# A change to a kernel

A Trainium2 kernel in raw Bass. Each change is traced through the code before it is run; then its result is given, and at the end why.

## The inputs

From the reference program:

~~~python
D_MODEL = 1024
BATCH = 1
SEQ = 512
DEPTH = 2
N_EVEN = (DEPTH + 1) // 2
N_ODD = DEPTH // 2
D_FF = 2816
GRID_W = 64
Q_BLOCK = 128
ROPE_THETA = 10000.0
EPS = 1e-6
MLA_HEADS = 8
MLA_Q_RANK = 256
MLA_KV_RANK = 128
MLA_NOPE = 64
MLA_ROPE = 32
MLA_V = 64
DIFF_HEADS = 8
DIFF_HEAD = 32
AB_SIZES = (MLA_Q_RANK, MLA_KV_RANK, MLA_ROPE,
            DIFF_HEADS * 2 * DIFF_HEAD, DIFF_HEADS * 2 * DIFF_HEAD, DIFF_HEADS * 2 * DIFF_HEAD)
AB_SPLITS = [int(v) for v in np.cumsum(AB_SIZES)[:-1]]
AB_IN = int(sum(AB_SIZES))
AB_CAT = MLA_HEADS * MLA_V + DIFF_HEADS * 2 * DIFF_HEAD
C_HEADS = 16
C_KV_HEADS = 4
C_GROUPS = C_HEADS // C_KV_HEADS
C_HEAD = 64
C_SIZES = (C_HEADS * C_HEAD, C_KV_HEADS * C_HEAD, C_KV_HEADS * C_HEAD)
C_SPLITS = [int(v) for v in np.cumsum(C_SIZES)[:-1]]
C_IN = int(sum(C_SIZES))
kernel_name = "hybrid_mla_diff_axialgqa_macaron"
~~~

The reference program's inputs, by name, type and shape:

~~~text
x: float32 [1, 512, 1024]
ffn1_norm: float32 [2, 1024]
ffn1_w_gate: float32 [2, 1024, 2816]
ffn1_w_up: float32 [2, 1024, 2816]
ffn1_w_down: float32 [2, 2816, 1024]
mix_norm: float32 [2, 1024]
ffn2_norm: float32 [2, 1024]
ffn2_w_gate: float32 [2, 1024, 2816]
ffn2_w_up: float32 [2, 1024, 2816]
ffn2_w_down: float32 [2, 2816, 1024]
ab_w_in: float32 [1, 1024, 1952]
mla_q_lora_norm: float32 [1, 256]
mla_w_uq: float32 [1, 256, 768]
mla_kv_lora_norm: float32 [1, 128]
mla_w_ukv: float32 [1, 128, 1024]
mla_q_norm: float32 [1, 96]
mla_k_norm: float32 [1, 96]
diff_q_norm: float32 [1, 32]
diff_k_norm: float32 [1, 32]
diff_lambda_q1: float32 [1, 32]
diff_lambda_k1: float32 [1, 32]
diff_lambda_q2: float32 [1, 32]
diff_lambda_k2: float32 [1, 32]
diff_subln: float32 [1, 64]
ab_w_out: float32 [1, 1024, 1024]
c_w_in: float32 [1, 1024, 1536]
c_q_norm: float32 [1, 64]
c_k_norm: float32 [1, 64]
c_w_out: float32 [1, 1024, 1024]
~~~

## The kernel

This version passes the check below. Parts that the changes do not touch are left out, as marked.

~~~python
import math
from contextlib import ExitStack
import numpy as np
import concourse.bass as bass
from concourse import mybir
P = 128
D_MODEL, SEQ, D_FF, GRID_W = 1024, 512, 2816, 64
THETA, EPS = 10000.0, 1e-6
KD = D_MODEL // P
FT = D_FF // P
TT = SEQ // P
MLA_H, NOPE, ROPE, V_D = 8, 64, 32, 64
QK_D = NOPE + ROPE
Q_RANK, KV_RANK = 256, 128
DIFF_H, DIFF_D = 8, 32
GQA_H, GQA_KV, GQA_D = 16, 4, 64
# ... lines 17 to 22 left out
AB_GROUPS, AB_W = 4, AB_TOK // 4
C_TOK = (GQA_H + 2 * GQA_KV) * GQA_D
C_GROUPS, C_W = 3, C_TOK // 3
# ... lines 26 to 46 left out
AX = mybir.AxisListType
# ... lines 48 to 55 left out
def adone(n):
    return n + 5
def afree(n, ring):
    return n + (5 - ring)
def build_kernel(nc, x_in, weights, gains, lat_gain, rot_in, head_gains, rot_c_in, head_gains_c,
                 lam_in, subln_in, out):
    with ExitStack() as ctx:
# ... lines 63 to 76 left out
        ident = sb("ident", [P, P])
# ... lines 78 to 87 left out
        p_buf, pT, qT, kT, negmax, rowsum, rinv, ratio = shared(
            ("p_buf", [P, 4, SEQ], F32), ("pT", [P, 2, SEQ], F32), ("qT", [P, 4, SEQ], F32R),
            ("kT", [P, 4, SEQ], F32R), ("negmax", [P, 160], F32),
            ("rowsum", [P, 160], F32), ("rinv", [P, 160], F32), ("ratio", [P, 32], F32))
        _, qT_mla, kT_mla = shared(("below_qT", [P, 6, SEQ], F32), ("qT_mla", [P, 4, SEQ], F32),
                                   ("kT_mla", [P, 4, SEQ], F32))
# ... lines 94 to 105 left out
        _, sq_room = shared(("below_oT_lo", [P, KD * SEQ], F32), ("sq_room", [P, 4, 1024], F32))
        _, qa, qd, ka, kd = shared(("below", [P, 2 * KD * SEQ + TT * (C_TOK + D_MODEL) + 2048], F32),
                                   ("qa", [P, SEQ], F32), ("qd", [P, SEQ], F32), ("ka", [P, SEQ], F32),
                                   ("kd", [P, SEQ], F32))
        h_hi = sb("h_hi", [P, FT, SEQ], F32R)
        h_lo = sb("h_lo", [P, FT, SEQ], F32R)
        bank = [ctx.enter_context(nc.psum_tensor(f"bank{b}", [P, 512], F32)) for b in range(8)]
# ... lines 113 to 115 left out
        s_b, pT_b, o_b, tr_b = bank[0:4], bank[4:6], bank[6], bank[7]
# ... lines 117 to 126 left out
        tables_made = sem("tables_made")
# ... lines 128 to 152 left out
        tok_act = sem("tok_act")
        tok_dve = sem("tok_dve")
# ... lines 155 to 158 left out
        hs_ready = sem("hs_ready")
        q_step = sem("q_step")
        q_prep = sem("q_prep")
        k_step = sem("k_step")
        k_prep = sem("k_prep")
        pads_zero = sem("pads_zero")
        tr_done = sem("tr_done")
# ... lines 166 to 169 left out
        p_done = sem("p_done")
        r_diff = sem("r_diff")
        ratio_done = sem("ratio_done")
        w_done = sem("w_done")
        pT_done = sem("pT_done")
# ... lines 175 to 187 left out
        tok = [slice(t * P, (t + 1) * P) for t in range(TT)]
# ... lines 189 to 194 left out
        ss_c = ss[:, 0:80].rearrange("p (t h) -> p t h", t=TT)
        ss_o = ss[:, 196:228].rearrange("p (t h) -> p t h", t=TT)
        qb, kb = (tmp[:, k:k + 2, :].rearrange("p a n -> p (a n)") for k in (0, 2))
# ... lines 198 to 201 left out
        def tables(src, specs):
            got, at = [], 0
# ... lines 204 to 209 left out
        class Diff:
            parts, heads, steps, q_steps = 2, 1, 4, 2
# ... lines 212 to 218 left out
        class Mla:
            parts, heads, steps, q_steps = 1, 1, 2, 1
# ... lines 221 to 225 left out
            def o_at(i, sub, a, t):
                return ab_o[:, t, bass.ds(i * (2 * V_D) + sub * V_D, V_D)]
        class Gqa:
            parts, heads, steps, q_steps = 1, 2, 4, 2
# ... lines 230 to 232 left out
            def v(i, sub, c):
                return c_tok[:, c, bass.ds(i * V_D + CV0, V_D)]
            @staticmethod
            def o_at(i, sub, a, t):
                return c_o[:, t, bass.ds(i * (4 * GQA_D) + (2 * sub + a) * GQA_D, V_D)]
# ... lines 238 to 258 stand in the diff
            return n * (cfg.steps - 1) + (cfg.T0 - cfg.H0 + k)
        def parts_of(cfg, keys):
            d = kd if keys else qd
            w = DIFF_D if cfg is Diff else GQA_D
            n_el = TT * GQA_D * (2 if cfg is Gqa and not keys else 1)
            full = d[:, 0:n_el].rearrange("p (g d) -> p g d", d=w)
            b_r = kb_r if keys else qb_r
            if cfg is Diff and not keys:
                parts = b_r.rearrange("p (g c h d) -> p g c h d", c=2, h=2, d=w)
                hi, lo = parts[:, :, :, 0, :], parts[:, :, :, 1, :]
            elif cfg is Diff:
                parts = b_r.rearrange("p (g h c d) -> p g h c d", c=2, h=2, d=w)
                hi, lo = parts[:, :, 0, :, :], parts[:, :, 1, :, :]
            elif keys:
                parts = b_r.rearrange("p (h g c d) -> p h g c d", c=2, h=2, d=w)
                hi, lo = parts[:, 0, :, :, :], parts[:, 1, :, :, :]
            else:
                parts = b_r.rearrange("p (g h d) -> p g h d", h=2, d=w)
                hi, lo = parts[:, :, 0, :], parts[:, :, 1, :]
            if len(hi.shape) == 4:
                full = full[:, :, None, :].to_broadcast(list(hi.shape))
            return full, hi, lo
        def parts_free(eng, cfg, keys, n):
            eng.wait_ge(tr_done, tr_step(cfg, n - 1, cfg.steps - 1 if keys else cfg.q_steps - 1))
            apart(eng)
        def prepare(eng, cfg, keys, i, sub, n, stages):
            a, b, c = (ka, kb, kc) if keys else (qa, qb, qc)
            d = kd if keys else qd
            step_sem, out_sem = (k_step, k_prep) if keys else (q_step, q_prep)
            steps = 2 if cfg is Mla else 4
# ... lines 289 to 356 left out
        EVERY = range(6)
        def heads(v, d):
# ... lines 359 to 363 left out
        c_sums = [[(heads(c_tok[:, :, CK0:CV0], GQA_D), ss_c[:, :, GQA_H:])]]
        c_sums += [[(heads(c_tok[:, t:t + 2, g * C_W:(g + 1) * C_W], GQA_D), ss_c[:, t:t + 2, g * 8:g * 8 + 8])
                    for t in (0, 2)] for g in range(2)]
        MLA_SUMS, DIFF_SUMS = len(mla_sums), len(mla_sums) + len(diff_sums)
        C_SUMS = [DIFF_SUMS, DIFF_SUMS + 1, DIFF_SUMS + 3, DIFF_SUMS + 5]
# ... lines 369 to 371 left out
        TABLES_AB, TABLES_C = 6, 2
        AB_COPIES, AB_TOKS = 2 * AB_GROUPS + 8, 3 * AB_GROUPS + 6 + 7
        @block.sync
        def _(sp):
# ... lines 376 to 380 left out
            for dst, src in ((rot, rot_in), (hg, head_gains), (lam_v, lam_in), (subln, subln_in)):
                sp.dma_start(dst[:], src).then_inc(consts_loaded, 16)
# ... lines 383 to 394 left out
        def _(pool):
# ... lines 396 to 399 left out
            def split_range(a, b):
                n = (b - a) // RING
                if n > 1:
                    with pool.Fori(0, n) as i:
# ... lines 404 to 408 left out
            pool.memset(ident[:], 0.0).then_inc(consts_made, 1)
            pool.wait_ge(consts_made, 1)
            pool.affine_select(out=ident[:], in_=ident[:], compare_op=ALU.not_equal, fill=1.0, base=0,
                               pattern=[[-1, P]], channel_multiplier=1).then_inc(consts_made, 1)
            pool.memset(ones_d[:], 1.0 / D_MODEL).then_inc(consts_made, 1)
# ... lines 414 to 436 stand in the diff
                pool.tensor_tensor(ab_tok[:, t, DQ0:DK0], od, od, ALU.mult).then_inc(sub_sq, 1)
# ... lines 438 to 444 stand in the diff
            def split_hi(a, i=0, step=0):
                s = a % RING
# ... lines 447 to 469 left out
            def out_chunks(q, u0, per):
                n = q + 1
                with act.Fori(0, KD // 4) as i:
                    for mm in range(4):
# ... lines 474 to 478 left out
                        act.activation(xg_hi[:, bass.ds(m, 1), :].rearrange("p a n -> p (a n)"),
                                       x[:, bass.ds(m, 1), :].rearrange("p a n -> p (a n)"), ACT.Copy,
                                       scale=gain[:, n, bass.ds(m, 1)]).then_inc(xg_hi_done, 1)
# ... lines 482 to 488 left out
            def copy_groups(u, toks, banks, dst, width, g):
                for t in (0, 2):
                    act.wait_ge(tok_done, toks + t + 1)
                    act.activation(dst[:, t, g * width:(g + 1) * width], banks[t][:, 0:width], ACT.Copy,
                                   scale=rstd_tok[:, t:t + 1]).then_inc(tok_act, 1)
            def head_squares(at, sums):
                for k, (src, _) in enumerate(sums):
                    if at + k >= 4:
                        act.wait_ge(hs_red, at + k - 3)
                    act.activation(squares(at + k, src), src, ACT.Square).then_inc(hs_sq, 1)
            def head_roots(at, views, d):
                act.wait_ge(hs_red, at)
# ... lines 501 to 509 stand in the diff
                    else:
                        dst = (qT[:, 2 * sub + k, :] if k < cfg.q_steps else
# ... lines 512 to 563 stand in the diff
                    act.activation(oT_hi[:, k, :], oT_b[k % 2][:], ACT.Copy, scale=scales[k]).then_inc(oT_hi_done, 1)
            act.wait_ge(gains_loaded, 16 * 2)
# ... lines 566 to 595 left out
            for o in range(16):
# ... lines 597 to 602 left out
                dst = (q_tok[:, t, half * 384:half * 384 + 384] if o < 8 else
# ... lines 604 to 606 left out
                act.activation(dst, bank[o % 8][:, 0:n_el], ACT.Copy, scale=r).then_inc(tok_act, 1)
            for g in range(1, AB_GROUPS):
                for k in range(4):
                    split_hi(u0 + AB_G1 + 4 * (g - 1) + k + LEAD)
                    if g == 3 and k == 0:
                        act.wait_ge(tok_dve, 14)
                        act.wait_ge(tok_act, 14)
                        head_squares(MLA_SUMS, diff_sums)
                    if g == 3 and k == 1:
                        head_roots(DIFF_SUMS, [ss[:, 68:196]], DIFF_D)
                if g == 1:
                    act.wait_ge(tok_dve, 10)
                    act.wait_ge(tok_act, 10)
                    head_squares(0, mla_sums)
                    act.wait_ge(hs_keys, 1)
# ... lines 622 to 629 stand in the diff
            transposed_out(0, [1.0] * 4 + [subln[:, 0:1]] * 4)
            out_chunks(1, AB_AT + AB_OUT, 1)
# ... lines 632 to 634 left out
            out_chunks(3, FFN_AT[2] + 2 * FT, DOWN_U)
            def group_squares(g):
# ... lines 637 to 645 stand in the diff
                for k in range(4):
                    split_hi(C_AT + 4 * g + k + LEAD)
                    if g == 2 and k == 0:
                        head_roots(C_SUMS[2], [ss_c[:, :, 0:8], ss_c[:, :, GQA_H:]], GQA_D)
                if g == 0:
                    token_stat(C_NORM)
                    act.wait_ge(rstd_ready, C_NORM + 1)
# ... lines 653 to 659 stand in the diff
            u0 = FFN_AT[3] + 2 * FT + LEAD
            loops = (N_UNITS - u0) // RING
            with act.Fori(0, loops) as i:
# ... lines 663 to 667 left out
        def _(dve):
            def at_chunk(buf, m):
                return buf[:, m, :] if isinstance(m, int) else buf[:, bass.ds(m, 1), :].rearrange("p a n -> p (a n)")
# ... lines 671 to 683 left out
            def ffn_tile(c, u0, n, j, jj):
                p = jj % 2
                first = jj < 2
# ... lines 687 to 732 left out
            def copy_groups(u, toks, banks, dst, width, g):
                for t in (1, 3):
# ... lines 735 to 738 left out
                    dve.tensor_scalar(dst[:, t, g * width:(g + 1) * width], banks[t][:, 0:width],
                                      rstd_tok[:, t:t + 1], None, ALU.mult).then_inc(tok_dve, 1)
            def head_sums(at, sums):
                for k, (src, dst) in enumerate(sums):
                    dve.wait_ge(hs_sq, at + k + 1)
                    dve.tensor_reduce(dst, squares(at + k, src), AX.X, ALU.add).then_inc(hs_red, 1)
            def head_inverse(k, views):
                dve.wait_ge(hs_std, k)
# ... lines 747 to 777 stand in the diff
                                             scalar=lam[:, 0:1], in1=rowsum[:, bass.ds(sat, 1)], op0=ALU.mult,
                                             op1=ALU.mult).then_inc(ratio_done, 1)
# ... lines 780 to 788 stand in the diff
                        dve.wait_ge(r_done, sat + (1 - Mla.S0))
# ... lines 790 to 833 stand in the diff
                    dve.scalar_tensor_tensor(out=oT_lo[:, k, :], in0=oT_b[k % 2][:], scalar=scales[k],
                                             in1=oT_hi[:, k, :].bitcast(F32), op0=ALU.mult,
# ... lines 836 to 844 left out
            for k, scale in enumerate((QK_D ** -0.5, 1.0, DIFF_D ** -0.5, 1.0)):
                seg = rot[:, 512 * k:512 * k + 512]
                dve.scalar_tensor_tensor(out=seg, in0=seg, scalar=scale, in1=hg[:, 512 * k:512 * k + 512],
                                         op0=ALU.mult, op1=ALU.mult).then_inc(tables_made, 1)
            dve.tensor_scalar(subln[:], subln[:], 1.0 - LAM_INIT, None, ALU.mult).then_inc(tables_made, 1)
            dve.tensor_tensor(lam_p[:], lam_v[:, 0:4:2, :], lam_v[:, 1:4:2, :], ALU.mult).then_inc(lam_step, 1)
            dve.wait_ge(lam_step, 1)
            dve.tensor_reduce(lam[:, 0:2], lam_p[:], AX.X, ALU.add).then_inc(lam_step, 1)
            dve.wait_ge(lam_exp, 1)
            dve.scalar_tensor_tensor(out=lam[:, 0:1], in0=lam[:, 3:4], scalar=-LAM_INIT, in1=lam[:, 2:3],
                                     op0=ALU.add, op1=ALU.subtract).then_inc(tables_made, 1)
# ... lines 856 to 877 left out
            for o in range(1, 16, 2):
# ... lines 879 to 883 left out
                dst = (q_tok[:, t, half * 384:half * 384 + 384] if o < 8 else
# ... lines 885 to 887 left out
                dve.tensor_scalar(dst, bank[o % 8][:, 0:n_el], r, None, ALU.mult).then_inc(tok_dve, 1)
            for g in range(1, AB_GROUPS):
                if g == 1:
                    head_sums(0, mla_sums)
                    dve.wait_ge(hs_red, MLA_SUMS)
                    dve.tensor_tensor(ss_k, ss_k, ss_kr[:, :, None].to_broadcast([P, TT, MLA_H]),
                                      ALU.add).then_inc(hs_keys, 1)
                    head_inverse(1, [ss[:, 0:64]])
# ... lines 896 to 910 stand in the diff
            for t in range(TT):
# ... lines 912 to 922 left out
            for k, scale in enumerate((GQA_D ** -0.5, 1.0)):
                cut = slice(1024 * k, 1024 + 512 * k)
                seg = rot_c[:, cut]
                dve.scalar_tensor_tensor(out=seg, in0=seg, scalar=scale, in1=hg[:, cut],
                                         op0=ALU.mult, op1=ALU.mult).then_inc(tables_made, 1)
            dve.wait_ge(tables_made, TABLES_AB + TABLES_C)
            for g in range(C_GROUPS):
                copy_groups(C_AT + 4 * g + 3, AB_TOKS + 3 * g, c_b[g % 2], c_tok, C_W, C_ORDER[g])
                if g < 2:
                    head_sums(C_SUMS[g], c_sums[g])
# ... lines 933 to 944 stand in the diff
            out_chunks(5, FFN_AT[3] + 2 * FT, DOWN_U, 0.5, last=True)
        @block.tensor
        def _(pe):
            def product(dst, a_hi, a_lo, b_hi, b_lo, start, stop):
                pe.matmul(dst, a_lo, b_hi, start=start, stop=False)
                pe.matmul(dst, a_hi, b_lo, start=False, stop=False)
                return pe.matmul(dst, a_hi, b_hi, start=False, stop=stop)
            def feature_unit(dst, u, s, in_hi, in_lo, k0, nk, start, stop, before=None):
                pe.wait_ge(lo_ready, u + 1)
                for r in range(nk):
                    if before is not None:
                        before(k0 + r)
                    c = slice(r * P, (r + 1) * P)
                    last = product(dst, w_hi[s][:, c], w_lo[s][:, c], in_hi[:, k0 + r, :], in_lo[:, k0 + r, :],
                                   start and r == 0, stop and r == nk - 1)
                last.then_inc(unit_used, 1)
# ... lines 961 to 994 left out
            def token_stat(n):
                pe.wait_ge(acc_done, KD * (n + 1))
                for t in range(TT):
                    last = pe.matmul(tok_stat_b[:, t:t + 1], acc[:, tok[t]], ones_d[:, 0:1], start=True, stop=True)
                last.then_inc(stat_done, 1)
            def token_group(u0, banks, width, n_unit=4, before=None):
                for kk in range(n_unit):
# ... lines 1002 to 1004 left out
                    if kk < n_unit - 1:
                        for r in range(2):
                            if before is not None:
                                before(2 * kk + r)
                            for t in range(TT):
                                w = slice(r * width, (r + 1) * width)
                                last = product(banks[t][:, 0:width], xg_hi[:, 2 * kk + r, tok[t]],
                                               xg_lo[:, 2 * kk + r, tok[t]], w_hi[s][:, w], w_lo[s][:, w],
                                               kk == 0 and r == 0, False)
                        last.then_inc(unit_used, 1)
                    else:
                        for t in range(TT):
                            for r in range(2):
                                if before is not None:
                                    before(2 * kk + r)
                                w = slice(r * width, (r + 1) * width)
                                last = product(banks[t][:, 0:width], xg_hi[:, 2 * kk + r, tok[t]],
# ... lines 1022 to 1030 stand in the diff
                    elif cfg is Gqa and buf is kb:
                        at = TT * k + t
# ... lines 1033 to 1110 stand in the diff
                    if o is ab_o and k == 4:
                        pe.wait_ge(sub_done, TT)
                    if k >= 2:
                        pe.wait_ge(oT_ready, base + k - 1)
                    for t in range(TT):
                        last = pe.transpose(oT_b[k % 2][:, tok[t]], o[:, t, k * P:(k + 1) * P], ident[:])
                    last.then_inc(oT_done, 1)
# ... lines 1118 to 1129 left out
            def copies_done(n):
                def wait():
                    pe.wait_ge(tok_act, n)
                    pe.wait_ge(tok_dve, n)
                return wait
# ... lines 1135 to 1147 left out
            for t in range(TT):
                last = pe.matmul(tok_stat_b[:, 2 * TT + t:2 * TT + t + 1], lat_sq[:, 2, tok[t]], ones_lat[:, 1:2],
# ... lines 1150 to 1153 left out
            for o in range(16):
# ... lines 1155 to 1159 left out
                if o == 4:
                    pe.wait_ge(tok_act, 2)
                    pe.wait_ge(tok_dve, 2)
                if o >= 8:
                    pe.wait_ge(tok_dve if o % 2 else tok_act, 2 + (o - 8) // 2 + 1)
                if o < 8:
                    for r in range(2):
                        w = slice(r * 384, (r + 1) * 384)
                        last = product(bank[o % 8][:, 0:384], lat_hi[:, r, tok[t]], lat_lo[:, r, tok[t]],
                                       w_hi[s][:, w], w_lo[s][:, w], r == 0, r == 1)
                else:
                    w = slice(half * 512, (half + 1) * 512)
                    last = product(bank[o % 8][:], lat_hi[:, 2, tok[t]], lat_lo[:, 2, tok[t]], w_hi[s][:, w],
                                   w_lo[s][:, w], True, True)
                last.then_inc(unit_used if o in (3, 7, 15) else tok_done, 1)
            for g in range(1, AB_GROUPS):
                pe.wait_ge(tok_act, 4 + 2 * g if g > 1 else 8)
                pe.wait_ge(tok_dve, 4 + 2 * g if g > 1 else 8)
                if g == 2:
                    pe.wait_ge(tok_act, 10)
                    pe.wait_ge(tok_dve, 10)
                if g == 3:
                    pe.wait_ge(tok_act, 12)
                    pe.wait_ge(tok_dve, 12)
# ... lines 1184 to 1192 stand in the diff
            down(1, 2)
            ffn(2)
            down(2, 3)
            for g in range(C_GROUPS):
                if g == 1:
                    pe.wait_ge(std_done, C_NORM + 1)
                if g == 2:
                    pe.wait_ge(tok_act, AB_COPIES + 2)
                    pe.wait_ge(tok_dve, AB_COPIES + 2)
                token_group(C_AT + 4 * g, c_b[g % 2], C_W,
                            before=xg_wait(C_NORM) if g == 0 else None)
# ... lines 1204 to 1210 stand in the diff
            down(3, 5)
def units_of(w):
# ... lines 1213 to 1228 left out
def rotary_tables():
# ... lines 1230 to 1233 left out
    parts = [mla_c, s32, mla_c, s32, two_c, two_s, two_c, two_s]
# ... lines 1235 to 1243 left out
def spread(g):
# ... lines 1245 to 1294 left out
~~~

## The check

Each version is built for the chip and then run in the instruction-level simulator with its race detector on. The run must end, and the outputs must be finite and agree with the reference within bounds. A version can fail by a data race, a semaphore race, a deadlock, NaN or inf, wrong values, a read of memory that it has not written, or a refusal by the build. The simulator fills memory that was never written with NaN and refuses most reads of bytes that still belong to an earlier tile. The race detector takes semaphore waits and drains, with what follows from them, as order. Queue order serves between TensorE's matmuls and transposes, except in the row-tile case below; on another engine it does not order a compute instruction's write after an earlier compute instruction's read, whatever the distance. It also counts as data races, when nothing orders them, two engines on one PSUM bank and 32-partition quadrant, reads included; two matmuls from different row tiles of one tiling mode into one bank and quadrant; and two Pool instructions in which different Q7 cores both read or both write the same 16 partitions, the cores being counted from each operand's start partition. A wait on an engine's compute instruction covers its earlier compute instructions. Most reads of SBUF or PSUM bytes last written under another tensor's name are refused, padding included.

## Change 1, to the kernel above

~~~diff
--- before.py
+++ after.py
@@ -238,21 +238,37 @@
         ITERS = 4
         def apart(eng):
             eng.sem_inc(waits_taken, 1)
-        def block_at(cfg, n, bl):
+        def block_at(pair, bl):
+            cfg, _, _, n = pair
             return n * (TT * cfg.heads) + (cfg.B0 + bl)
-        def score_at(cfg, n, bl, part):
+        def score_at(pair, bl, part):
+            cfg, _, _, n = pair
             return n * (TT * cfg.heads * cfg.parts) + (cfg.S0 + bl * cfg.parts + part)
-        def pair_at(i, sub, ahead):
-            return (i + (sub + ahead) // 2, (sub + ahead) % 2)
-        def each_pair(eng, body, peel=False):
-            if peel:
+        def blocks(pair):
+            return TT * pair[0].heads
+        def slot_of(pair, bl, part=0):
+            return bl % 4 if pair[0].parts == 1 else 2 * (bl % 2) + part
+        def neighbour(cfgs, pair, k):
+            cfg, i, sub, n = pair
+            if not isinstance(n, int):
+                return cfg, i + (sub + k) // 2, (sub + k) % 2, n + k
+            at = cfgs.index(cfg) * 2 * ITERS + n + k
+            if not 0 <= at < 2 * ITERS * len(cfgs):
+                return None
+            m = at % (2 * ITERS)
+            return cfgs[at // (2 * ITERS)], m // 2, m % 2, m
+        def each_pair(eng, cfgs, body):
+            def one(cfg, i, sub, n):
+                here = (cfg, i, sub, n)
+                body(here, lambda k: neighbour(cfgs, here, k))
+            for cfg in cfgs:
                 for sub in range(2):
-                    body(0, sub, sub, 2)
-            with eng.Fori(1 if peel else 0, ITERS - 1) as i:
+                    one(cfg, 0, sub, sub)
+                with eng.Fori(1, ITERS - 1) as i:
+                    for sub in range(2):
+                        one(cfg, i, sub, i * 2 + sub)
                 for sub in range(2):
-                    body(i, sub, i * 2 + sub, 2)
-            for sub in range(2):
-                body(ITERS - 1, sub, (ITERS - 1) * 2 + sub, 1 - sub)
+                    one(cfg, ITERS - 1, sub, (ITERS - 1) * 2 + sub)
         def tr_step(cfg, n, k):
             return n * cfg.steps + (4 + cfg.T0 + k + 1)
         def act_copied(cfg, n, k):
@@ -414,23 +430,27 @@
             pool.memset(ones_lat[:, 0:1], 1.0 / Q_RANK).then_inc(consts_made, 1)
             pool.memset(ones_lat[:, 1:2], 1.0 / KV_RANK).then_inc(consts_made, 1)
             pool.memset(eps[:], EPS).then_inc(consts_made, 1)
-            def all_keys(cfg, first=0, end=ITERS):
-                with pool.Fori(first, end) as i:
+            def pair_prep(cfg, i, sub, n):
+                if cfg is Diff:
+                    for stages in (range(4), (5,)):
+                        prepare(pool, cfg, False, i, sub, n, stages)
+                        prepare(pool, cfg, True, i, sub, n, stages)
+                else:
+                    prepare(pool, cfg, True, i, sub, n, EVERY)
+            def all_preps(cfg, first=0):
+                with pool.Fori(first, ITERS) as i:
                     for sub in range(2):
-                        n = i * 2 + sub
-                        if cfg is Diff:
-                            for stages in (range(4), (5,)):
-                                prepare(pool, cfg, False, i, sub, n, stages)
-                                prepare(pool, cfg, True, i, sub, n, stages)
-                        else:
-                            prepare(pool, cfg, True, i, sub, n, EVERY)
+                        pair_prep(cfg, i, sub, i * 2 + sub)
             split_range(0, AB_AT + AB_OUT + LEAD)
             pool.wait_ge(tables_made, TABLES_AB)
             pool.wait_ge(hs_ready, 2)
-            all_keys(Diff)
+            pool.wait_ge(k_prep, 1)
+            for stages in (range(4), (5,)):
+                prepare(pool, Diff, True, 0, 1, 1, stages)
+            all_preps(Diff, 1)
             pool.wait_ge(tr_done, tr_step(Diff, 2 * ITERS - 1, 3))
             pool.memset(kb[:, 0:SEQ].rearrange("p (t d) -> p t d", t=TT)[:, :, QK_D:P], 0.0).then_inc(pads_zero, 1)
-            all_keys(Mla)
+            all_preps(Mla)
             pool.wait_ge(o_out, adone(TT * DIFF_H - 1))
             for t in range(TT):
                 od = ab_o[:, t, MLA_H * V_D:]
@@ -438,7 +458,7 @@
             split_range(AB_AT + AB_OUT + LEAD, C_AT + C_OUT + LEAD)
             pool.wait_ge(tables_made, TABLES_AB + TABLES_C)
             pool.wait_ge(hs_ready, 3)
-            all_keys(Gqa)
+            all_preps(Gqa)
             split_range(C_AT + C_OUT + LEAD, N_UNITS)
         @block.scalar
         def _(act):
@@ -501,9 +521,9 @@
                 for v in views:
                     last = act.activation(v, v, ACT.Sqrt, scale=1.0 / d, bias=eps[:])
                 last.then_inc(hs_std, 1)
-            def attention(cfg, late=None):
-                nb = TT * cfg.heads
-                def copy_operand(n, sub, k):
+            def attention(cfgs, late=None):
+                def copy_operand(pair, k):
+                    cfg, _, sub, n = pair
                     act.wait_ge(tr_done, tr_step(cfg, n, k))
                     if cfg is Mla:
                         dst = qT_mla[:, 2 * sub, :]
@@ -512,52 +532,49 @@
                                kT[:, 2 * sub + k - cfg.q_steps, :])
                     act.activation(dst, tr_b[:], ACT.Copy).then_inc(tr_act, 1)
                 def hi_parts(n, keys):
-                    full, hi, _ = parts_of(cfg, keys)
+                    full, hi, _ = parts_of(Diff, keys)
                     step_sem = k_step if keys else q_step
                     act.wait_ge(step_sem, n * 4 + 3)
-                    parts_free(act, cfg, keys, n)
+                    parts_free(act, Diff, keys, n)
                     act.activation(hi, full, ACT.Copy).then_inc(step_sem, 1)
-                def exps(n, bl):
+                def exps(pair, bl):
+                    cfg, _, _, n = pair
                     for part in range(cfg.parts):
-                        sat = score_at(cfg, n, bl, part)
-                        slot = bl % 4 if cfg.parts == 1 else 2 * (bl % 2) + part
+                        sat, slot = score_at(pair, bl, part), slot_of(pair, bl, part)
                         act.wait_ge(max_done, sat + 1)
-                        act.wait_ge(pT_done, afree(block_at(cfg, n, bl), 4 // cfg.parts))
+                        ring = 2 if cfg is Mla and isinstance(n, int) and n == 0 else 4 // cfg.parts
+                        act.wait_ge(pT_done, afree(block_at(pair, bl), ring))
                         apart(act)
                         act.activation(p_buf[:, slot, :], s_b[slot][:], ACT.Exp, bias=negmax[:, bass.ds(sat, 1)],
                                        accum_out=rowsum[:, bass.ds(sat, 1)]).then_inc(p_done, 1)
-                def copy_pT(n, bl):
-                    b = block_at(cfg, n, bl)
+                def copy_pT(pair, bl):
+                    b = block_at(pair, bl)
                     act.wait_ge(pT_done, adone(b))
                     act.wait_ge(o_done, afree(b, 2))
                     act.activation(pT[:, bl % 2, :], pT_b[bl % 2][:], ACT.Copy).then_inc(pT_ready, 1)
-                def pair(i, sub, n, ahead):
+                def work(pair, at):
+                    nb, nxt, after = blocks(pair), at(1), at(2)
                     for bl in range(nb):
                         if bl + 1 < nb:
-                            exps(n, bl + 1)
-                        elif ahead:
-                            exps(n + 1, 0)
-                        if bl == 0 and ahead:
-                            copy_operand(n + 1, 1 - sub, 0)
-                        if bl == 1 and ahead and cfg.steps == 4:
-                            copy_operand(n + 1, 1 - sub, 2)
-                        copy_pT(n, bl)
-                        if bl == 0 and ahead and cfg.steps == 4:
-                            copy_operand(n + 1, 1 - sub, 1)
-                        if cfg is Diff and ahead == 2 and bl in (1, 2):
-                            hi_parts(n + 2, keys=(bl == 2))
-                if cfg is Diff:
-                    hi_parts(0, False)
-                    hi_parts(0, True)
-                for k in range(cfg.steps - 1):
-                    copy_operand(0, 0, k)
-                exps(0, 0)
-                if cfg is Diff:
-                    hi_parts(1, False)
+                            exps(pair, bl + 1)
+                        elif nxt:
+                            exps(nxt, 0)
+                        if nxt and (bl == 0 or bl == 1 and nxt[0].steps == 4):
+                            copy_operand(nxt, 2 * bl)
+                        copy_pT(pair, bl)
+                        if nxt and bl == 0 and nxt[0].steps == 4:
+                            copy_operand(nxt, 1)
+                        if after and after[0] is Diff and bl in (1, 2):
+                            hi_parts(after[3], keys=(bl == 2))
+                        if late is not None:
+                            late(pair, bl)
+                first = (cfgs[0], 0, 0, 0)
+                for k in range(cfgs[0].steps - 1):
+                    copy_operand(first, k)
+                exps(first, 0)
+                if cfgs[0] is Diff:
                     hi_parts(1, True)
-                if late is not None:
-                    late()
-                each_pair(act, pair)
+                each_pair(act, cfgs, work)
             def transposed_out(base, scales):
                 for k in range(KD):
                     act.wait_ge(oT_done, base + k + 1)
@@ -622,8 +639,7 @@
                     head_roots(MLA_SUMS, [ss[:, 0:64]], QK_D)
                 copy_groups(u0 + AB_G1 + 4 * g - 1, 16 + 3 * (g - 1), bank[0:4] if g % 2 else bank[4:8],
                             ab_tok, AB_W, g)
-            attention(Diff)
-            attention(Mla)
+            attention([Diff, Mla])
             act.wait_ge(sub_sum, 1)
             act.activation(ss[:, 196:228], ss[:, 196:228], ACT.Sqrt, scale=1.0 / V_D,
                            bias=eps[:]).then_inc(sub_std, 1)
@@ -637,9 +653,15 @@
                 act.wait_ge(tok_dve, AB_COPIES + 2 * g + 2)
                 act.wait_ge(tok_act, AB_COPIES + 2 * g + 2)
                 head_squares(C_SUMS[g], c_sums[g])
-            def last_heads():
-                group_squares(2)
-                head_roots(C_SUMS[3], [ss_c[:, :, 8:GQA_H]], GQA_D)
+            def last_heads(pair, bl):
+                if isinstance(pair[3], int) and pair[3] == 0:
+                    if bl == 2:
+                        act.wait_ge(tok_dve, AB_COPIES + 6)
+                        act.wait_ge(tok_act, AB_COPIES + 6)
+                    if bl in (2, 4):
+                        head_squares(C_SUMS[2] + bl // 2 - 1, c_sums[2][bl // 2 - 1:bl // 2])
+                    if bl == 7:
+                        head_roots(C_SUMS[3], [ss_c[:, :, 8:GQA_H]], GQA_D)
             act.dma_start(rot_c[:], rot_c_in).then_inc(rot_c_loaded, 16)
             act.dma_start(hg[:, 0:1536], head_gains_c).then_inc(rot_c_loaded, 16)
             for g in range(C_GROUPS):
@@ -653,7 +675,7 @@
                 copy_groups(C_AT + 4 * g + 3, AB_TOKS + 3 * g, c_b[g % 2], c_tok, C_W, C_ORDER[g])
                 if g < 2:
                     group_squares(g)
-            attention(Gqa, late=last_heads)
+            attention([Gqa], late=last_heads)
             transposed_out(KD, [1.0] * KD)
             out_chunks(4, C_AT + C_OUT, 1)
             ffn(3)
@@ -747,31 +769,23 @@
                 for v in views:
                     last = dve.reciprocal(v, v)
                 last.then_inc(hs_ready, 1)
-            def first_queries(cfg):
-                if cfg is not Diff:
-                    prepare(dve, cfg, False, 0, 0, 0, EVERY)
-            def attention(cfg, late=None):
-                nb = TT * cfg.heads
-                def queries(i, sub, n, stages):
-                    if cfg is not Diff:
-                        prepare(dve, cfg, False, i, sub, n, stages)
-                spread_stages = {1: (0, 1), 2: (2,), 3: (3,)} if cfg is Mla else {b + 2: (b,) for b in EVERY}
-                def copy_operand(n, sub):
+            def attention(cfgs, late=None):
+                spread = {Mla: {1: (0, 1), 2: (2,), 3: (3,)}, Gqa: {b + 2: (b,) for b in EVERY}}
+                def copy_operand(pair):
+                    cfg, _, sub, n = pair
                     dve.wait_ge(tr_done, tr_step(cfg, n, cfg.steps - 1))
                     dst = kT_mla[:, 2 * sub, :] if cfg is Mla else kT[:, 2 * sub + 1, :]
                     dve.tensor_copy(dst, tr_b[:]).then_inc(tr_dve, 1)
-                def maxima(n, bl):
-                    for part in range(cfg.parts):
-                        sat = score_at(cfg, n, bl, part)
-                        slot = bl % 4 if cfg.parts == 1 else 2 * (bl % 2) + part
+                def maxima(pair, bl):
+                    for part in range(pair[0].parts):
+                        sat = score_at(pair, bl, part)
                         dve.wait_ge(s_done, sat + 1)
-                        dve.tensor_reduce(negmax[:, bass.ds(sat, 1)], s_b[slot][:], AX.X, ALU.max,
+                        dve.tensor_reduce(negmax[:, bass.ds(sat, 1)], s_b[slot_of(pair, bl, part)][:], AX.X, ALU.max,
                                           negate=True).then_inc(max_done, 1)
-                def combine(n, bl):
-                    sat = score_at(cfg, n, bl, 0)
-                    b = n * nb + bl
-                    p1, p2 = p_buf[:, 2 * (bl % 2), :], p_buf[:, 2 * (bl % 2) + 1, :]
-                    dve.wait_ge(p_done, adone(score_at(cfg, n, bl, 1)))
+                def combine(pair, bl):
+                    sat, b = score_at(pair, bl, 0), block_at(pair, bl)
+                    p1, p2 = (p_buf[:, slot_of(pair, bl, part), :] for part in range(2))
+                    dve.wait_ge(p_done, adone(score_at(pair, bl, 1)))
                     dve.reciprocal(rinv[:, bass.ds(sat, 2)], rowsum[:, bass.ds(sat, 2)]).then_inc(r_diff, 1)
                     dve.wait_ge(r_diff, b + 1)
                     dve.scalar_tensor_tensor(out=ratio[:, bass.ds(b, 1)], in0=rinv[:, bass.ds(sat + 1, 1)],
@@ -780,9 +794,9 @@
                     dve.wait_ge(ratio_done, b + 1)
                     dve.scalar_tensor_tensor(out=p1, in0=p2, scalar=ratio[:, bass.ds(b, 1)], in1=p1,
                                              op0=ALU.mult, op1=ALU.add).then_inc(w_done, 1)
-                def out_block(i, sub, n, bl):
-                    b = block_at(cfg, n, bl)
-                    sat = score_at(cfg, n, bl, 0)
+                def out_block(pair, bl):
+                    cfg, i, sub, n = pair
+                    b, sat = block_at(pair, bl), score_at(pair, bl, 0)
                     if cfg.parts == 1:
                         dve.wait_ge(p_done, adone(sat))
                         dve.reciprocal(rinv[:, bass.ds(sat, 1)], rowsum[:, bass.ds(sat, 1)]).then_inc(r_done, 1)
@@ -790,44 +804,52 @@
                     dve.wait_ge(o_done, adone(b))
                     dve.tensor_scalar(cfg.o_at(i, sub, bl // TT, bl % TT), o_b[:, 0:V_D],
                                       rinv[:, bass.ds(sat, 1)], None, ALU.mult).then_inc(o_out, 1)
-                def pair(i, sub, n, ahead):
+                def queries(pair, stages):
+                    cfg, i, sub, n = pair
+                    if cfg is Mla and isinstance(n, int) and n == 0 and 0 in stages:
+                        dve.wait_ge(tr_done, tr_step(Diff, 2 * ITERS - 1, 1))
+                        dve.memset(qb[:, 0:SEQ].rearrange("p (t d) -> p t d", t=TT)[:, :, QK_D:P],
+                                   0.0).then_inc(pads_zero, 1)
+                    prepare(dve, cfg, False, i, sub, n, stages)
+                def work(pair, at):
+                    cfg, nb, prev, nxt, after = pair[0], blocks(pair), at(-1), at(1), at(2)
                     for bl in range(nb):
-                        if cfg.parts == 2:
-                            combine(n, bl)
+                        if cfg is Diff:
+                            combine(pair, bl)
                             if bl > 1:
-                                out_block(i, sub, n, bl - 2)
-                            elif not (isinstance(n, int) and n == 0):
-                                out_block(*pair_at(i, sub, -1), n - 1, nb + bl - 2)
-                        if bl > 0:
-                            if bl + 2 < nb:
-                                maxima(n, bl + 2)
-                            elif ahead:
-                                maxima(n + 1, bl + 2 - nb)
-                        if bl == 1 and ahead:
-                            copy_operand(n + 1, 1 - sub)
-                        if cfg.parts == 1 and bl > 0:
-                            out_block(i, sub, n, bl - 1)
-                        if ahead == 2 and bl in spread_stages:
-                            queries(*pair_at(i, sub, 2), n + 2, spread_stages[bl])
-                        if bl == 0 and cfg is Mla and not ahead:
+                                out_block(pair, bl - 2)
+                            elif prev:
+                                out_block(prev, nb + bl - 2)
+                        elif bl == 0 and prev and prev[0] is Diff:
+                            out_block(prev, blocks(prev) - 2)
+                        if bl + 2 < nb:
+                            maxima(pair, bl + 2)
+                        elif nxt:
+                            maxima(nxt, bl + 2 - nb)
+                        if bl == 1 and nxt:
+                            copy_operand(nxt)
+                        if cfg is not Diff:
+                            if bl > 0:
+                                out_block(pair, bl - 1)
+                            elif prev:
+                                out_block(prev, blocks(prev) - 1)
+                        if after and after[0] in spread and bl in spread[after[0]]:
+                            queries(after, spread[after[0]][bl])
+                        if bl == 0 and cfg is Mla and not nxt:
                             dve.wait_ge(sub_sq, TT)
                             dve.tensor_reduce(ss_o, heads(ab_tok[:, :, DQ0:DK0], V_D), AX.X,
                                               ALU.add).then_inc(sub_sum, 1)
-                    if ahead:
-                        maxima(n + 1, 2)
-                    if cfg.parts == 1:
-                        out_block(i, sub, n, nb - 1)
-                    elif not ahead:
-                        out_block(i, sub, n, nb - 2)
-                        out_block(i, sub, n, nb - 1)
-                copy_operand(0, 0)
-                maxima(0, 0)
-                maxima(0, 1)
-                queries(0, 1, 1, EVERY)
-                maxima(0, 2)
-                if late is not None:
-                    late()
-                each_pair(dve, pair, peel=cfg.parts == 2)
+                        if late is not None:
+                            late(pair, bl)
+                    if not nxt:
+                        out_block(pair, nb - 1)
+                first = (cfgs[0], 0, 0, 0)
+                copy_operand(first)
+                maxima(first, 0)
+                prepare(dve, cfgs[0], False, 0, 1, 1, (4,))
+                maxima(first, 1)
+                prepare(dve, cfgs[0], False, 0, 1, 1, (5,))
+                each_pair(dve, cfgs, work)
             def transposed_out(base, scales):
                 for k in range(KD):
                     dve.wait_ge(oT_hi_done, base + k + 1)
@@ -896,15 +918,14 @@
                 if g == 3:
                     head_sums(MLA_SUMS, diff_sums)
                     head_inverse(2, [ss[:, 68:196]])
+                    dve.wait_ge(tables_made, TABLES_AB)
+                    dve.wait_ge(hs_ready, 2)
+                    prepare(dve, Diff, False, 0, 0, 0, EVERY)
+                    prepare(dve, Diff, True, 0, 0, 0, EVERY)
+                    prepare(dve, Diff, False, 0, 1, 1, range(4))
                 copy_groups(u0 + AB_G1 + 4 * g - 1, 16 + 3 * (g - 1), bank[0:4] if g % 2 else bank[4:8],
                             ab_tok, AB_W, g)
-            dve.wait_ge(tables_made, TABLES_AB)
-            dve.wait_ge(hs_ready, 2)
-            attention(Diff)
-            dve.wait_ge(tr_done, tr_step(Diff, 2 * ITERS - 1, 3))
-            dve.memset(qb[:, 0:SEQ].rearrange("p (t d) -> p t d", t=TT)[:, :, QK_D:P], 0.0).then_inc(pads_zero, 1)
-            first_queries(Mla)
-            attention(Mla)
+            attention([Diff, Mla])
             dve.wait_ge(sub_std, 1)
             dve.reciprocal(ss[:, 196:228], ss[:, 196:228]).then_inc(sub_inv, 1)
             dve.wait_ge(sub_inv, 1)
@@ -933,12 +954,16 @@
                 if g == 1:
                     head_inverse(3, [ss_c[:, :, 0:8], ss_c[:, :, GQA_H:]])
                     dve.wait_ge(hs_ready, 3)
-                    first_queries(Gqa)
-            def last_heads():
-                head_sums(C_SUMS[2], c_sums[2])
-                head_inverse(4, [ss_c[:, :, 8:GQA_H]])
-                dve.wait_ge(hs_ready, 4)
-            attention(Gqa, late=last_heads)
+                    prepare(dve, Gqa, False, 0, 0, 0, EVERY)
+                    prepare(dve, Gqa, False, 0, 1, 1, range(4))
+            def last_heads(pair, bl):
+                n = pair[3]
+                if isinstance(n, int) and n == 0 and bl in (3, 5):
+                    head_sums(C_SUMS[2] + bl // 2 - 1, c_sums[2][bl // 2 - 1:bl // 2])
+                if isinstance(n, int) and n == 1 and bl == 0:
+                    head_inverse(4, [ss_c[:, :, 8:GQA_H]])
+                    dve.wait_ge(hs_ready, 4)
+            attention([Gqa], late=last_heads)
             transposed_out(KD, [1.0] * KD)
             out_chunks(4, C_AT + C_OUT, 1, 1.0)
             ffn(3)
@@ -1022,9 +1047,8 @@
                                                xg_lo[:, 2 * kk + r, tok[t]], w_hi[s][:, w], w_lo[s][:, w],
                                                False, r == 1)
                             last.then_inc(tok_done if t < TT - 1 else unit_used, 1)
-            def attention(cfg, before_scores=None):
-                nb = TT * cfg.heads
-                def source(k, t):
+            def attention(cfgs, before_scores):
+                def source(cfg, k, t):
                     buf, k = (qb, k) if k < cfg.q_steps else (kb, k - cfg.q_steps)
                     if cfg is Mla:
                         at = t
@@ -1033,78 +1057,84 @@
                     else:
                         at = 2 * t + k
                     return buf[:, at * P:(at + 1) * P]
-                def transposes(n, k):
+                def transposes(pair, k):
+                    cfg, _, _, n = pair
                     if k in (0, cfg.q_steps):
                         pe.wait_ge(k_prep if k else q_prep, n + (cfg.H0 + 1))
+                    if cfg is Mla and isinstance(n, int) and n == 0 and k == 0:
+                        pe.wait_ge(pads_zero, 2)
                     if k > 0:
                         pe.wait_ge(tr_act, act_copied(cfg, n, k))
                     elif not (cfg is Diff and isinstance(n, int) and n == 0):
                         pe.wait_ge(tr_dve, n + cfg.H0)
                     for t in range(TT):
-                        last = pe.transpose(tr_b[:, tok[t]], source(k, t), ident[:])
+                        last = pe.transpose(tr_b[:, tok[t]], source(cfg, k, t), ident[:])
                     last.then_inc(tr_done, 1)
-                def scores(n, sub, bl):
+                def scores(pair, bl):
+                    cfg, _, sub, n = pair
                     if bl == 0:
                         pe.wait_ge(tr_act, act_copied(cfg, n, cfg.steps - 1))
                         pe.wait_ge(tr_dve, n + (cfg.H0 + 1))
                     for part in range(cfg.parts):
-                        sat = score_at(cfg, n, bl, part)
-                        slot = bl % 4 if cfg.parts == 1 else 2 * (bl % 2) + part
-                        a = 2 * sub + bl // TT + part
-                        q, t = qT[:, a, tok[bl % TT]], 2 * sub + part
+                        sat = score_at(pair, bl, part)
+                        dst = s_b[slot_of(pair, bl, part)][:]
+                        a, t = 2 * sub + bl // TT + part, 2 * sub + part
+                        q = qT[:, a, tok[bl % TT]]
                         pe.wait_ge(p_done, afree(sat, 4))
                         if cfg is Gqa:
-                            pe.matmul(s_b[slot][:], q, kT[:, t + 1, :], start=True, stop=False)
-                            last = pe.matmul(s_b[slot][:], q, kT[:, t, :], start=False, stop=True)
+                            pe.matmul(dst, q, kT[:, t + 1, :], start=True, stop=False)
+                            last = pe.matmul(dst, q, kT[:, t, :], start=False, stop=True)
                         elif cfg is Diff:
-                            last = pe.matmul(s_b[slot][:], q, kT[:, t, :], start=True, stop=True)
+                            last = pe.matmul(dst, q, kT[:, t, :], start=True, stop=True)
                         else:
-                            last = pe.matmul(s_b[slot][:], qT_mla[:, a, tok[bl % TT]], kT_mla[:, t, :],
+                            last = pe.matmul(dst, qT_mla[:, a, tok[bl % TT]], kT_mla[:, t, :],
                                              start=True, stop=True)
                         last.then_inc(s_done, 1)
-                def transpose_p(n, bl):
-                    b = block_at(cfg, n, bl)
-                    if cfg.parts == 2:
-                        pe.wait_ge(w_done, n * nb + (bl + 1))
+                def transpose_p(pair, bl):
+                    b = block_at(pair, bl)
+                    if pair[0] is Diff:
+                        pe.wait_ge(w_done, b + 1)
                     else:
-                        pe.wait_ge(p_done, adone(score_at(cfg, n, bl, 0)))
+                        pe.wait_ge(p_done, adone(score_at(pair, bl, 0)))
                     pe.wait_ge(pT_ready, afree(b, 2))
-                    src = p_buf[:, bl % 4 if cfg.parts == 1 else 2 * (bl % 2), :]
+                    src = p_buf[:, slot_of(pair, bl), :]
                     for c in range(TT):
                         last = pe.transpose(pT_b[bl % 2][:, tok[c]], src[:, tok[c]], ident[:])
                     last.then_inc(pT_done, 1)
-                def values(i, sub, n, bl):
-                    b = block_at(cfg, n, bl)
+                def values(pair, bl):
+                    cfg, i, sub, n = pair
+                    b = block_at(pair, bl)
                     pe.wait_ge(pT_ready, adone(b))
                     pe.wait_ge(o_out, afree(b, 1))
                     for c in range(TT):
                         last = pe.matmul(o_b[:, 0:V_D], pT[:, bl % 2, tok[c]], cfg.v(i, sub, c),
                                          start=(c == 0), stop=(c == TT - 1))
                     last.then_inc(o_done, 1)
-                def pair(i, sub, n, ahead):
+                def work(pair, at):
+                    nb, prev, nxt = blocks(pair), at(-1), at(1)
                     for bl in range(nb):
-                        if bl < 2 and ahead:
-                            transposes(n + 1, bl if cfg.steps == 2 else 2 * bl)
+                        if nxt and bl < 2:
+                            transposes(nxt, bl if nxt[0].steps == 2 else 2 * bl)
+                        if bl + 2 < nb:
+                            scores(pair, bl + 2)
+                        elif nxt:
+                            scores(nxt, bl + 2 - nb)
+                        transpose_p(pair, bl)
+                        if nxt and bl < 2 and nxt[0].steps == 4:
+                            transposes(nxt, 2 * bl + 1)
                         if bl > 0:
-                            if bl + 2 < nb:
-                                scores(n, sub, bl + 2)
-                            elif ahead:
-                                scores(n + 1, 1 - sub, bl + 2 - nb)
-                        transpose_p(n, bl)
-                        if bl < 2 and ahead and cfg.steps == 4:
-                            transposes(n + 1, 2 * bl + 1)
-                        if bl > 0:
-                            values(i, sub, n, bl - 1)
-                    if ahead:
-                        scores(n + 1, 1 - sub, 2)
-                    values(i, sub, n, nb - 1)
-                for k in range(cfg.steps):
-                    transposes(0, k)
-                if before_scores is not None:
-                    before_scores()
-                for bl in range(3):
-                    scores(0, 0, bl)
-                each_pair(pe, pair)
+                            values(pair, bl - 1)
+                        elif prev:
+                            values(prev, blocks(prev) - 1)
+                    if not nxt:
+                        values(pair, nb - 1)
+                first = (cfgs[0], 0, 0, 0)
+                for k in range(cfgs[0].steps):
+                    transposes(first, k)
+                before_scores()
+                scores(first, 0)
+                scores(first, 1)
+                each_pair(pe, cfgs, work)
             def transposed_out(base, o, blocks):
                 pe.wait_ge(o_out, adone(blocks - 1))
                 for k in range(KD):
@@ -1184,9 +1214,7 @@
                 token_group(u0 + AB_G1 + 4 * (g - 1), bank[0:4] if g % 2 else bank[4:8], AB_W)
             pe.wait_ge(tok_act, AB_COPIES - 2)
             pe.wait_ge(tok_dve, AB_COPIES - 2)
-            attention(Diff, before_scores=copies_done(AB_COPIES))
-            pe.wait_ge(pads_zero, 2)
-            attention(Mla)
+            attention([Diff, Mla], copies_done(AB_COPIES))
             transposed_out(0, ab_o, TT * (DIFF_H + MLA_H))
             out_proj(1, AB_AT + AB_OUT, 0)
             ffn(1)
@@ -1204,7 +1232,7 @@
                 if g == 0:
                     token_stat(C_NORM)
             copies_done(AB_COPIES + 2 * C_GROUPS - 2)()
-            attention(Gqa, before_scores=copies_done(AB_COPIES + 2 * C_GROUPS))
+            attention([Gqa], copies_done(AB_COPIES + 2 * C_GROUPS))
             transposed_out(KD, c_o, TT * (DIFF_H + MLA_H + GQA_H))
             out_proj(4, C_AT + C_OUT, KD)
             ffn(3)
~~~

### Trace

1. Hunks in order.
   - Helpers: pairs become tuples, `neighbour` looks across configs, `each_pair` peels first and last i.
   - Pool: Diff query and key pair 0 leave it, and so does query pair 1. `wait_ge(k_prep, 1)` is added, then keys n=1, then `all_preps(Diff, 1)`.
   - ACT: `attention(cfgs)`, ring 2 for the first Mla pair, `hi_parts` only for `after` and once as `hi_parts(1, True)`, `late` spread over blocks.
   - DVE: first Diff preps move into g==3, the qb pad memset moves into `queries`, and outputs of the previous pair are delayed.
   - PE: the `pads_zero` wait sits in `transposes`, third scores move into bl 0, last values move into the next pair.
   - Calls: `attention([Diff, Mla])`, `attention([Gqa])`.

2. Neighbours. For Diff n=6, k=2: at = 0+6+2 = 8, m=0, giving Mla (0,0,0). For Mla n=7, k=1: at=16, None. For Gqa n=0, k=-1: None. In the middle loop i=1,2, so n=2..5; k=2 gives at most 7, and k=-1 with sub=0 gives (i-1, sub 1). All indices agree.

3. Counters. `adone(b)=b+5` means block b is done, with four counts in advance; `afree(b, r)=b+5-r` means block b-r is done. Diff blocks are 0..31, scores 0..63; Mla blocks start at 32, scores at 64.

4. Does Mla reuse a p_buf slot too early? Diff block 30 holds slots 0,1 and block 31 slots 2,3. Mla block 32 (slot 0) with ring 2 waits for 30; block 33 (slot 1) waits for 31; 34 (slot 2) waits for 32; 35 waits for 33. The second halves were read by `combine` before `w_done`, hence before `pT_done`. At Mla n=1, block 36 waits for 32, its own slot. The special ring closes this one.

5. Score banks: Mla score 64 waits `p_done` of 60, which was slot 0; 65 waits 61; 66 waits 62; 67 waits 63. The exp had itself waited on `max_done`, so the DVE read is covered too.

6. Operands. below_qT is 6*512 = 3072 floats, the size of p_buf plus pT, so qT_mla and kT_mla appear to lie on qT and kT. Mla n=0 is written during Diff n=7. It writes slot 0 of each; Diff n=7 has sub=1 and reads slots 2,3. Diff n=6, which read 0,1, issued its last scores at its bl=1, before Mla's transposes, and ACT/DVE wait on `tr_done`, which covers earlier PE work. Mla n=1 writes slot 2 while Mla 0 runs, after Diff 7's last scores. PE reads these bytes as qT_mla and kT_mla, the names they were written under.

7. Pads. At Diff 6 bl=1 DVE waits `tr_step(Diff, 7, 1)`; PE issued that transpose at Diff 6 bl=0, so no cycle forms. Pool waits for step 3, issued at Diff 6 bl=1, then clears kb. PE waits `pads_zero` 2 at Diff 7 bl=0, before the first Mla transpose. The same `tr_done` wait puts pool's last query preparation before DVE takes over `q_prep`.

8. The handover run by hand. PE at Mla bl 0: transposes of Mla 1, scores(Mla 0, 2), transpose_p(32), values(31). Values(31) needs `o_out` of 30; DVE emits `out_block(prev, 2)` (30) first at Mla bl 0, then maxima(2), then out 31. ACT: exps(Mla 0, 0) at Diff 7 bl 3 needs max 64, which DVE made at Diff 7 bl 2 from scores PE issued at bl 2. Nothing waits on a later item of its own chain.

9. Within Gqa: at bl 1 PE transposes step 2 after ACT's copy of step 1 (end of ACT bl 0), then step 3 after ACT's copy of step 2 (before copy_pT(1)); DVE copies step 3 in its bl 1. At bl 0 values(prev) follows transpose_p, and DVE emits out(prev last) at the same bl. The order runs through.

10. Early Diff preparation on DVE at g==3: is ab_tok there? ACT squared these heads after `tok_dve` 14 and `tok_act` 14, and DVE waited on `hs_sq`, so groups 0..2 are ordered before it. Group 3 is copied to other columns, and pool formerly read the same data at `hs_ready` 2. PE's first transposes need counts of 14, not group 3 on DVE, so DVE's delay cannot block them even if a stage of n=1 waits on `tr_done`.

11. Gqa preparation of n=1 at g==1 takes heads 2,3; `head_inverse(3, ...)` covers heads 0:8 and the keys. Heads 8:16: ACT squares at bl 2 and 4, DVE sums at 3 and 5 (`bl // 2 - 1` is 0 and 1), ACT roots at 7, DVE inverse at n=1 bl 0. Their first query is n=4, prepared during n=2. The counts of 22 at bl 2 are already due from `copies_done`. Where `squares` places its result is left out, but its place was already written after the first Gqa exps before this change.

12. DVE and pool now share the Diff query preparations on q_step/q_prep. DVE does n=0 and n=1, the last in stages 4 and 5 between `maxima(first, 0)` and `each_pair`; pool continues at n=2. What holds pool? Key stage 5 of n=1 needs ACT's `hi_parts(1, True)`, which follows exps(first, 0), which needs `max_done` 2 from `maxima(first, 0)`. That comes before DVE's stages 4 and 5, so this chain does not order pool's query n=2 behind them. The keys got an explicit `pool.wait_ge(k_prep, 1)`; queries got no `q_prep` wait in the printed lines.

13. Can `prepare` itself hold pool? Its body is left out. It rewrites qd, which stage 5 of the preceding pair reads; pool ran both before, and queue order does not cover a write after a read there. So some wait or drain that covers this read must precede the write of qd. Whether it stands at stage 0, before qa and the first q_step increment, the printed lines do not say. This stays an open risk of a data or semaphore race, not a finding.

14. Subnorm: the last Mla pair at bl 0 waits `sub_sq` TT; pool needs `o_out` of block 31, written at Mla 0 bl 0, and its Mla key preparations, which end before pair 7. It closes.

15. Weighing: slot rings, aliases, pads and handover close by printed waits. The riskiest access is pool's first query write for Diff n=2 beside DVE's n=1 stages; the line to close it would be in `prepare`, whose qd reuse already requires a wait or drain that covers the previous pair's read. No fault is shown, so the forecast is a pass, with a race as the main alternative.

Verdict before the run: it passes the check (chance of passing: 66 in 100).

### Result

The version failed with a semaphore race.

~~~text
SemaphoreRace: Pool (I-185) increments semaphore 148:q_step from 8 to 9 and is not ordered after DVE (I-3832)'s wait for it >= 8, which can be met by DVE (I-3826) (incremented it to 8) and also by this update: on hardware the wait may pass after either.
~~~

## Why change 1 failed

Another version passed the same check. Against the failing version:

~~~diff
--- before.py
+++ after.py
@@ -447,6 +447,7 @@
             pool.wait_ge(k_prep, 1)
             for stages in (range(4), (5,)):
                 prepare(pool, Diff, True, 0, 1, 1, stages)
+            pool.wait_ge(q_prep, 2)
             all_preps(Diff, 1)
             pool.wait_ge(tr_done, tr_step(Diff, 2 * ITERS - 1, 3))
             pool.memset(kb[:, 0:SEQ].rearrange("p (t d) -> p t d", t=TT)[:, :, QK_D:P], 0.0).then_inc(pads_zero, 1)
~~~

Diff preparations take four counts of `q_step` per pair: ACT's `hi_parts`, whose query calls for pairs 0 and 1 the change removes, waits for `n * 4 + 3` and adds one. DVE now does query pairs 0 and 1, so pair 1 takes the count to 8. By position, I-3826 is likely the increment of `prepare(dve, cfgs[0], False, 0, 1, 1, (4,))`, and I-3832 the wait in stage `(5,)`. Pool's `all_preps(Diff, 1)` starts at n=2 and makes the ninth increment.

Pool's key preparation for n=1 waits on ACT's `hi_parts(1, True)`, which follows `exps(first, 0)` and so needs only `maxima(first, 0)`. DVE issues its stages 4 and 5 after that, so Pool may increment before the wait for 8 is taken. The message rests on the deciding rule: an increment able to meet a wait that did not count it must be ordered after that wait or after the increments that the wait counted.

`pool.wait_ge(q_prep, 2)` cures this: stage 5 of pair 1 gives the second `q_prep`, so the wait for 8 has been taken. Before the change, Pool itself did stages 0 to 3 and stage 5 of every Diff query pair, with ACT's `hi_parts` between them, so Pool took the stage 5 waits in its own stream ahead of its next pair's increments.

On a chip an early Pool increment could stand in for DVE's eighth. Two reductions lie between the DVE stages, and `prepare` is partly left out, so whether data would be damaged is unclear (not run).

The trace in hindsight. Step 12 reached the exact place: "queries got no `q_prep` wait in the printed lines", and its chain correctly ended at `maxima(first, 0)`. Step 13 kept it as an open risk but inferred that `prepare` holds a guard on rewriting qd, and step 15 forecast a pass on that inference.

Such a guard protects data. It orders the counter only if it stands before the first `q_step` increment, and step 13 itself noted that this was not shown. DVE and Pool now both increment `q_step` for Diff query pairs. The `act.wait_ge(step_sem, n * 4 + 3)` in `hi_parts` and its `.then_inc(step_sem, 1)` fix pair 1's end at 8, so Pool's next increment is the ninth. The added `pool.wait_ge(k_prep, 1)` shows the handover guarded for keys, with no counterpart for queries. Step 13 also called this possibly a data race; the run reported only the semaphore race. The passing version adds the missing query wait.

To carry over. When a change splits the increments of one counting semaphore between two engines, find the wait that places the second engine's first increment after the first engine's last wait on that count, or after the increments that this wait counts. A guard on the data buffer does not close this unless it precedes that increment.
